# A change to a kernel

A Trainium2 kernel in Tile. Each change is traced through the code before it is run; then its result is given, and at the end why.

## The inputs

From the reference program:

~~~python
D_MODEL = 1024
BATCH = 1
SEQ = 128
DEPTH = 1
DEC_BATCH = 1
DEC_SEQ = 512
PAST_LEN = 128
GRID_W = 64
HEAD_DIM = 64
RW_HEADS = 8
RW_WIDTH = RW_HEADS * HEAD_DIM
NA_HEADS = 8
NA_WIDTH = NA_HEADS * HEAD_DIM
LORA_DECAY = 64
LORA_ICLR = 64
LORA_GATE = 128
NA_ROWS = 8
NA_COLS = 16
NA_QCOLS = 16
NA_KCOLS = 32
Q_BLOCK = 128
FF_HIDDEN = -(-8 * D_MODEL // (3 * 256)) * 256
RW_COLS = 3 * RW_WIDTH + 2 * LORA_DECAY + 2 * LORA_ICLR + LORA_GATE
NA_IN_COLS = 3 * NA_WIDTH
IN_COLS = RW_COLS + NA_IN_COLS + 2 * D_MODEL
RW_SPLITS = (RW_WIDTH, 2 * RW_WIDTH, 3 * RW_WIDTH,
             3 * RW_WIDTH + 2 * LORA_DECAY,
             3 * RW_WIDTH + 2 * LORA_DECAY + 2 * LORA_ICLR)
IN_SPLITS = (RW_COLS, RW_COLS + NA_IN_COLS, RW_COLS + NA_IN_COLS + D_MODEL)
RMS_EPS = 1e-6
GN_EPS = 64e-5
L2_EPS = 1e-12
NEG_INF = -1e30
kernel_name = "hybrid_rwkv7_natten_prefix_step"
~~~

The reference program's inputs, by name, type and shape:

~~~text
x_prompt: float32 [1, 128, 1024]
x_sample: float32 [1, 512, 1024]
state_rwkv: float32 [1, 1, 2, 8, 64, 64]
cache_na_k: float32 [1, 1, 128, 8, 64]
cache_na_v: float32 [1, 1, 128, 8, 64]
c: float32 [1, 1024]
c_ctx: float32 [1024]
norm1_g: float32 [1, 1024]
norm2_g: float32 [1, 1024]
w_ada: float32 [1, 1024, 6144]
b_ada: float32 [1, 6144]
w_in: float32 [1, 1024, 5504]
shift_mu: float32 [1, 2, 1920]
rw_w0: float32 [1, 2, 512]
rw_w_up: float32 [1, 2, 64, 512]
rw_a0: float32 [1, 2, 512]
rw_a_up: float32 [1, 2, 64, 512]
rw_g_up: float32 [1, 128, 512]
rw_k_k: float32 [1, 512]
rw_k_a: float32 [1, 512]
rw_r_k: float32 [1, 8, 64]
rw_ln_g: float32 [1, 512]
rw_ln_b: float32 [1, 512]
na_q_g: float32 [1, 64]
na_k_g: float32 [1, 64]
na_rpb: float32 [1, 8, 15, 31]
w_o_rwkv: float32 [1, 512, 1024]
w_o_na: float32 [1, 512, 1024]
w_out: float32 [1, 1024, 1024]
ffn_w1: float32 [1, 1024, 2816]
ffn_w3: float32 [1, 1024, 2816]
ffn_w2: float32 [1, 2816, 1024]
~~~

## The kernel

This version passes the check below. Parts that the changes do not touch are left out, as marked.

~~~python
from contextlib import ExitStack
import concourse.bass as bass
import concourse.tile as tile
from concourse import mybir
from concourse._compat import with_exitstack
F32 = mybir.dt.float32
F32R = mybir.dt.float32r
AF = mybir.ActivationFunctionType
ALU = mybir.AluOpType
PSUM = bass.MemoryType.PSUM
DRAM = bass.MemoryType.DRAM
P = 128
NT = 640
NS = 512
H2 = 320
DEC_C = 0.6065306597126334
# ... lines 17 to 27 stand in the diff
for _n, _w in (("mu0", 15), ("mu1", 15), ("w0", 8), ("a0", 8), ("kk", 4), ("ka", 4), ("rk", 4),
               ("lg", 4), ("lb", 4), ("qg", 1), ("kg", 1), ("n1", 8), ("n2", 8), ("bada", 48),
               ("c", 16)):
    CO[_n] = _o
# ... lines 32 to 35 left out
for _n, _w in (("ident", 128), ("blkj", 128), ("blk1", 128), ("strict", 64), ("incl", 64),
               ("blk2", 2), ("sel", 2), ("scan", 640), ("nam", 96)):
    KO[_n] = _o
    _o += _w
NCONST = _o
def V(ap, dims, off=0):
# ... lines 42 to 48 stand in the diff
    def open_pool(stack, name, bufs=1, space=None):
# ... lines 50 to 58 stand in the diff
        cn[0] += 1
        return f"{s}_{cn[0]}"
    K = cp.tile([P, NCONST], F32, name="K")
    C = cp.tile([P, NCOL], F32, name="C")
    sp.dma_start(C, cols)
    def kc(n, w, rows=slice(0, P)):
        return K[rows, KO[n]:KO[n] + w]
    def col(n, i=0, rows=slice(0, P)):
        return C[rows, CO[n] + i:CO[n] + i + 1]
    ident = kc("ident", 128)
# ... lines 69 to 78 stand in the diff
    def split(hi, lo, src):
        act.copy(hi, src)
        dve.tensor_tensor(out=lo, in0=src, in1=hi.bitcast(F32), op=ALU.subtract)
    def feat_gen(ps, chunk, act_hl, nk, t0, t1, width=128, wcol=0, k0=0):
        hi, lo = chunk
        xh, xl = act_hl
        n = 0
        for kt in range(nk):
            a = kt * width + wcol
            for (w, x) in ((hi, xh), (hi, xl), (lo, xh)):
                pe.matmul(ps[:, :t1 - t0], w[:, a:a + 128], x[:, k0 + kt, t0:t1],
                          start=n == 0, stop=n == 3 * nk - 1)
                n += 1
                yield
    def feat_mm(*args, **kw):
        for _ in feat_gen(*args, **kw):
            pass
    halves = ((0, H2), (H2, NT))
# ... lines 97 to 100 left out
    act.activation(ct_, cc, AF.Tanh, scale=0.5)
    dve.scalar_tensor_tensor(out=ct_, in0=ct_, scalar=1.0, in1=cc, op0=ALU.add, op1=ALU.mult)
    dve.tensor_scalar(out=cs[:, :, 0:2], in0=ct_, scalar1=0.5, scalar2=None, op0=ALU.mult)
    adr = dp.tile([2, 6144], F32, name="adr")
    tna_d = dp.tile([8, P, NT], F32, name="tna_d")
# ... lines 106 to 112 stand in the diff
        sp.dma_start(w, w_ada[kt * 128:(kt + 1) * 128, g * 2048:(g + 1) * 2048])
        return w
    def ada_mm(ps, w, kt):
        for j in range(4):
            pe.matmul(ps[32 * j:32 * j + 32, :], cs[:, kt, :], w[:, j * 512:(j + 1) * 512],
                      start=kt == 0, stop=kt == 7)
    mhalf = cp.tile([P, 16], F32, name="mhalf")
    pool.memset(mhalf, -0.5)
    def rms_rstd(pl, ssq, n, scale, eps, bufs=2):
# ... lines 122 to 128 left out
        act.activation(sq, x, AF.Square, accum_out=ssq)
# ... lines 130 to 133 left out
    def tok_block(pp, lhs_hl, chunks, kts, toks, tag="acc", bufs=5):
        pss = {i: pp.tile([P, 512], F32, tag=tag, bufs=bufs, name=nm("acc")) for i in toks}
        xh, xl = lhs_hl
        last = len(kts) - 1
        for ci, src in enumerate(chunks):
            hi, lo = wload(src)
            for k in range(2):
                ki = 2 * ci + k
                kt = kts[ki]
                for i in toks:
                    ts_ = slice(i * 128, (i + 1) * 128)
                    for n, (x, w) in enumerate(((xh, hi), (xl, hi), (xh, lo))):
                        pe.matmul(pss[i], x[:, kt, ts_], w[:, k * 512:(k + 1) * 512],
                                  start=ki == 0 and n == 0, stop=ki == last and n == 2)
        return pss
# ... lines 149 to 152 left out
    def derived():
# ... lines 154 to 157 left out
        dve.tensor_scalar(out=D[:, dhw0:dhw0 + 16], in0=C[:, CO["w0"]:CO["w0"] + 16], scalar1=0.5,
                          scalar2=None, op0=ALU.mult)
        dve.tensor_scalar(out=D[:, dhka:dhka + 4], in0=C[:, CO["ka"]:CO["ka"] + 4], scalar1=0.5,
                          scalar2=None, op0=ALU.mult)
        dve.tensor_scalar(out=D[:, dka1:dka1 + 4], in0=C[:, CO["ka"]:CO["ka"] + 4], scalar1=-0.5,
                          scalar2=1.0, op0=ALU.mult, op1=ALU.add)
        dve.tensor_scalar(out=D[:, dhrk:dhrk + 4], in0=C[:, CO["rk"]:CO["rk"] + 4], scalar1=0.5,
                          scalar2=None, op0=ALU.mult)
# ... lines 166 to 174 stand in the diff
    def hilo(n):
        return [hp.tile([P, 8, NT], F32R, tag=f"hp{i}", bufs=1, name=f"{n}{i}") for i in range(2)]
    hh, hl = hilo("h")
    with ExitStack() as s0:
        sb = open_pool(s0, "p0")
        pp = open_pool(s0, "pp0", bufs=4, space=PSUM)
# ... lines 181 to 197 left out
                ps = pp.tile([P, 512], F32, tag="tp", name=nm("xt"))
# ... lines 199 to 204 left out
        pc = pp.tile([P, 512], F32, tag="tp", name="pc")
        for q in range(4):
            pe.transpose(pc[:, q * 128:(q + 1) * 128], rows[:, q * 128:(q + 1) * 128], ident)
        A = sb.tile([P, 8, 2], F32, name="A")
# ... lines 209 to 215 left out
        for kt in range(8):
            t = sb.tile([P, NT], F32, tag="ht", bufs=2, name=nm("ht"))
            for g, (a, b) in enumerate(((0, 512), (512, NT))):
                act.activation(hh[:, kt, a:b], xT[:, kt, a:b], AF.Identity, bias=B[:, kt, g:g + 1],
                               scale=A[:, kt, g:g + 1])
# ... lines 221 to 224 left out
        U = usb.tile([P, 643], F32, tag=utag, bufs=ubufs, name=nm("U"))
# ... lines 226 to 242 left out
    def proj_shift(ci, out, ps_, usb, utag, ubufs):
        for _ in proj_gen(ci, out, ps_, usb, utag, ubufs, wload(w_rw[ci])):
            pass
    with ExitStack() as s1:
        sb = open_pool(s1, "p1")
# ... lines 248 to 272 left out
                    pst = pp.tile([P, 512], F32, tag="tp", name=nm("kc"))
# ... lines 274 to 295 left out
                    pst = pp.tile([P, 512], F32, tag="tp", name=nm("qt"))
# ... lines 297 to 321 left out
        with ExitStack() as s1b:
# ... lines 323 to 393 left out
            def mm1():
                return pp.tile([P, 512], F32, tag="mm", name=nm("mm"))
            def ada_gen():
                for g in (1, 2):
# ... lines 398 to 408 left out
                    for j in range(4):
                        b = 4 * g + j
                        sp.dma_start(adr[:, b * 512:(b + 1) * 512], rb[32 * j:32 * j + 2, :])
                    yield
            ada = ada_gen()
            def ada_some(n):
                for _ in range(n):
# ... lines 416 to 426 stand in the diff
            proj_shift(0, rt_, mm1, tb, "U", 2)
            ada_some(ADA)
            proj_shift(8, vp0[:, 64:704], mm1, tb, "U", 2)
            ada_some(18)
    with ExitStack() as s3:
        sb = open_pool(s3, "p3")
        pp = open_pool(s3, "pp3", bufs=2, space=PSUM)
        Nt = sb.tile([P, 64, 20], F32, name="Nt")
        Rt = sb.tile([P, 20, 64], F32, name="Rt")
        AKR = sb.tile([P, 2, 10, 3, 64], F32, name="AKR")
        Gr = sb.tile([P, 2, 10, 2, 64], F32, name="Gr")
        TOK = sb.tile([P, 2, 10, 2, 64], F32, name="TOK")
        ZSV = sb.tile([P, 10, 2, 2, 64], F32, name="ZSV")
        pool.memset(Nt, 0.0)
        pool.memset(Rt, 0.0)
        vp1 = sb.tile([P, 768], F32, name="vp1")
# ... lines 443 to 445 left out
            pool.memset(vp[d][:, 704:768], 0.0)
        v = vp0[:, 64:704]
        def t640(tag, bufs):
            return sb.tile([P, 643], F32, tag=tag, bufs=bufs, name=nm(tag))[:, :NT]
# ... lines 450 to 456 stand in the diff
            return ptile("fl")
        def tpps():
            return ptile("tp")
# ... lines 460 to 462 left out
            return ptile("Y")
        def c64(ap, d=0):
            if d == 0:
                return V(ap, [[64, 10], [1, 64]])
            return V(ap, [[-64, 10], [-1, 64]], 639)
        def inv_sqrt_bcast(sqt, scale, eps, ps_):
            ps = ps_()
            for i in range(5):
                pe.matmul(ps[:, 2 * i:2 * i + 2], sqt[:, i * 128:(i + 1) * 128], kc("blk2", 2),
                          start=True, stop=True)
            yield
            r = sb.tile([P, 10], F32, tag="r10", bufs=2, name=nm("r10"))
            dve.tensor_scalar(out=r, in0=ps[:, :10], scalar1=scale, scalar2=eps, op0=ALU.mult,
                              op1=ALU.add)
            pool.tensor_tensor(out=r, in0=r, in1=mhalf[:, :10], op=ALU.pow)
            yield
            act.copy(c64(sqt), V(r[:, :], [[1, 10], [0, 64]]))
            yield
            pa, pb = ps_(), ps_()
            for i in range(5):
                o = pa[:, i * 128:(i + 1) * 128] if i < 4 else pb[:, :128]
                pe.transpose(o, sqt[:, i * 128:(i + 1) * 128], ident)
            yield
            return pa, pb
        groups = (((0, 4), (4, 8), (8, 10)), ((2, 6), (6, 10), (0, 2)))
        def chunk_of(d, s):
            return s if d == 0 else (s + 2) % 10
        hrows = (slice(0, 64), slice(64, 128))
        def f5():
# ... lines 492 to 526 stand in the diff
                        else:
                            act.activation(dst[:, (1 - hf) * H2:(2 - hf) * H2],
# ... lines 529 to 534 stand in the diff
                                       op0=ALU.mult, op1=ALU.add)
                yield
                NK = sb.tile([P, 2, NT], F32, tag="nk5", bufs=1, name=nm("NK"))
                act.activation(NK[:, 1, :], ta, AF.Identity, scale=dcol(dhka, ct), bias=dcol(dka1, ct))
# ... lines 539 to 549 stand in the diff
                S.BK.append(BK)
                for h in range(2):
                    rr = hrows[h]
                    dve.scalar_tensor_tensor(out=BK[rr, :, h, :], in0=c64(NK[rr, 0, :]), scalar=-0.5,
# ... lines 554 to 562 left out
        def bonus(ct, S):
# ... lines 564 to 566 left out
            for hf in range(2):
                hs_ = slice(hf * H2, (hf + 1) * H2)
# ... lines 569 to 572 left out
        def akr(S, d):
            for h in range(2):
                rr = hrows[h]
# ... lines 576 to 579 left out
        def gram(S, d, gi, h):
            c0, c1 = groups[d][gi]
            n = c1 - c0
            own, oth = hrows[h], hrows[1 - h]
# ... lines 584 to 611 left out
        def btok(S, d, gi, h):
            c0, c1 = groups[d][gi]
            n = c1 - c0
            own = hrows[h]
# ... lines 616 to 620 left out
        def main(ct, S):
            for d in range(2):
                akr(S, d)
            for d in range(2):
                for gi in range(3):
                    for h in range(2):
                        gram(S, d, gi, h)
                        yield
                        vtok(S, d, gi, h)
                        yield
                    bd(S, d, gi)
            for d in range(2):
                for gi in range(3):
                    for h in range(2):
                        btok(S, d, gi, h)
                        yield
        def inv(ct, S):
            RL = sb.tile([P, 40, 32], F32, tag="nk5", bufs=1, name=nm("RL"))[:, :32, :]
            dve.transpose(RL, V(Nt[:, 0, :], [[20, 32], [1, 32]]))
            pool.affine_select(out=RL, in_=RL, pattern=[[1, 32], [-1, 32]], compare_op=ALU.is_gt,
                               fill=0.0, base=0, channel_multiplier=0)
            pool.memset(V(RL[:, 0, :], [[33, 32]]), 1.0)
            yield 2.5
            for s in range(1, 31):
# ... lines 645 to 650 left out
                dve.tensor_tensor(out=dst, in0=dst, in1=prv, op=ALU.add)
                yield 0.37 + n * s / 480
            RT = V(f5()[:, :], [[32, 32], [1, 32]])
# ... lines 654 to 660 stand in the diff
            for g in range(2):
                ph = tpps()
                phs.append(ph)
# ... lines 664 to 685 left out
        def chain(ct, S):
# ... lines 687 to 689 left out
            Y = {}
            for s in range(8):
                if s in (0, 4):
                    Y[0] = pp.tile([P, 512], F32, tag="Y", bufs=2, name=nm("Y"))
                if s == 0:
                    Y[1] = pp.tile([P, 512], F32, tag="Y", bufs=2, name=nm("Y"))
                items = [(s, d, chunk_of(d, s), d) for d in range(2)]
                if s < 2:
                    items += [(8 + s, d, chunk_of(d, 8 + s), 2 + d) for d in range(2)]
# ... lines 699 to 712 stand in the diff
                    if s < 7:
                        pool.tensor_tensor(out=zd[own, 0:2, :], in0=ZSV[own, s, :, h, :],
                                           in1=V(Dt[own, 0, :], [[12, 2], [0, 64]], s), op=ALU.mult)
                    if s == 0:
                        pool.memset(zd[own, 2:4, :], 0.0)
# ... lines 718 to 744 stand in the diff
                    for (sl, d, c, g) in todo:
# ... lines 746 to 752 stand in the diff
                            dve.tensor_tensor(out=V(ZSV[own, 1, 0, h, :], [[2048, 2], [128, 2], [1, 64]]),
                                              in0=V(px[own, :], [[128, 2], [64, 2], [1, 64]]),
                                              in1=V(zd[own, 0, :], [[128, 2], [64, 2], [1, 64]]), op=ALU.add)
                        else:
                            dve.tensor_tensor(out=ZSV[own, s + 1, :, h, :],
                                              in0=V(px[own, :], [[64, 2], [1, 64]]),
                                              in1=zd[own, 0:2, :], op=ALU.add)
                    if s == 1:
# ... lines 761 to 773 stand in the diff
                                      in1=V(Y[1][:, :], [[-1, 128]], 255), op=ALU.add)
                elif s == 3:
                    act.copy(y[:, 0:256], Y[0][:, 0:256])
                    act.copy(y[:, 256:512], V(Y[0][:, :], [[-1, 256]], 511))
                elif s == 7:
                    dve.tensor_tensor(out=y[:, 256:512], in0=y[:, 256:512], in1=Y[0][:, 0:256], op=ALU.add)
                    dve.tensor_tensor(out=y[:, 0:256], in0=y[:, 0:256],
# ... lines 781 to 787 stand in the diff
                pe.matmul(ps[:, :H2], kc("blkj", 128), y[:, hs_], start=True, stop=True)
                act.copy(yc[:, hs_], ps[:, :H2])
                act.activation(ysq[:, hs_], ps[:, :H2], AF.Square)
                yield
            pa, pb = yield from inv_sqrt_bcast(ysq, 1.0 / 64, 64e-5, chps)
            dve.tensor_tensor(out=yc[:, :512], in0=yc[:, :512], in1=pa[:, :512], op=ALU.mult)
            dve.tensor_tensor(out=yc[:, 512:], in0=yc[:, 512:], in1=pb[:, :128], op=ALU.mult)
            act.activation(yc, yc, AF.Identity, scale=col("lg", ct), bias=col("lb", ct))
            yield
            dve.tensor_tensor(out=yc, in0=yc, in1=S.bv, op=ALU.add)
            yield
# ... lines 799 to 805 stand in the diff
                yield
            if ct < 3:
                sp.dma_start(orw_d[ct], yc)
        def gate_gen(i, w):
            dst = trw_d[i] if i < 8 else tna_d[i - 8]
            for (a, b) in halves:
                t = sb.tile([P, H2], F32, tag="fl", bufs=2, name=nm("fl"))
# ... lines 813 to 815 left out
                sp.dma_start(dst[:, a:b], t)
        def o_load():
            o.extend(hilo("o"))
            for q in (4, 5, 6, 7, 0, 1, 2):
# ... lines 820 to 827 stand in the diff
            for c2 in range(2):
                c8 = 2 * cp + c2
                for (a, b) in halves:
                    t = sb.tile([P, H2], F32, tag="fl", bufs=2, name=nm("fl"))
                    sp.dma_start(t, tna_d[c8, :, a:b])
                    ps = flps()
# ... lines 834 to 849 stand in the diff
                while len(ws) < min(i + 2, len(units)):
                    ws.append(wload(units[len(ws)][0], pool))
                yield from units[i][1](ws[i])
        stage = [0, 0]
# ... lines 854 to 866 stand in the diff
                acc += rate * w
                for _ in range(int(acc)):
                    next(fill, None)
                acc -= int(acc)
                for i, (o_, r) in enumerate(others):
                    oacc[i] += r * w
                    while oacc[i] >= 1:
                        next(o_, None)
                        oacc[i] -= 1
            drain(fill)
        def state(ct):
            for h in range(2):
                own = hrows[h]
                sp.dma_start(ZSV[own, 0, :, h, :], stt[own, ct, :, :])
                pool.memset(ZSV[own, 8, :, h, :], 0.0)
        ms = tc.manual_schedule(engines=MANUAL) if MANUAL else ExitStack()
# ... lines 883 to 909 stand in the diff
    G = xpool.tile([P, 2, 1024], F32, name="G")
    m2 = xpool.tile([P, 8, 2], F32, name="m2")
    s2 = xpool.tile([P, 8, 2], F32, name="s2")
    def load_gate(b):
        ad = adr[:, :]
        for g in range(2):
            sp.dma_start(G[:, g, :], bass.AP(ad.tensor, ad.offset + g * 6144 + b * 512, [[0, P], [1, 1024]]))
    def add_gated(sb, ps, i, n, sl):
        g = 0 if i < 4 else 1
# ... lines 919 to 924 stand in the diff
        ml = ob.tile([P, 8, NT], F32R, name="ml")
# ... lines 926 to 951 stand in the diff
        sp.dma_start(arow, adr[:, 6 * 512:10 * 512])
        pc = pp.tile([P, 512], F32, tag="tp", name=nm("pc"))
        for kt in range(16):
            pe.transpose(pc[:, 2 * kt:2 * kt + 2], arow[:, kt * 128:(kt + 1) * 128], K[0:2, KO["ident"]:KO["ident"] + 2])
        dve.tensor_copy(s2, V(pc[:, :], [[2, 8], [1, 2]]))
        dve.tensor_scalar(out=m2, in0=V(pc[:, :], [[2, 8], [1, 2]], 16), scalar1=1.0, scalar2=None,
                          op0=ALU.add)
# ... lines 959 to 966 stand in the diff
                g = 0 if i < 4 else 1
                xn = tok_norm(sb, x2[i])
                for q in range(2):
                    ps = pp.tile([P, 512], F32, tag="tp", name=nm("xt"))
# ... lines 971 to 974 left out
                    for k in range(4):
                        kt = 4 * q + k
                        src = ps[:, k * 128:(k + 1) * 128]
                        if k < 2:
                            act.activation(t[:, k, :], src, AF.Identity, scale=m2[:, kt, g:g + 1],
                                           bias=s2[:, kt, g:g + 1])
# ... lines 981 to 1005 stand in the diff
                                             op1=ALU.mult)
                    dve.scalar_tensor_tensor(out=a, in0=a, scalar=0.5, in1=p3[:, :n], op0=ALU.mult,
                                             op1=ALU.mult)
                    split(uh[:, fi, a0:b0], ul[:, fi, a0:b0], a)
            nf = len(fts[part])
            for n in range(2):
                base = (0 if part == 0 else 12) + n * (6 if part == 0 else 5)
                pss = tok_block(pp, (uh, ul), [w2[base + q] for q in range(nf // 2)], list(range(nf)), range(5))
                for i in range(5):
                    sl = slice(n * 512, (n + 1) * 512)
# ... lines 1016 to 1019 left out
def _consts():
# ... lines 1021 to 1041 left out
    for ty, (j, band) in enumerate(((0, 0), (1, 8), (3, 32))):
        qc = 16 * j + np.arange(P)[:, None] // 8
        ws = np.clip(qc - 8, 0, 48)
        kk = band + np.arange(32)[None, :]
# ... lines 1046 to 1048 left out
def _layout(x):
# ... lines 1050 to 1058 left out
    parts = dict(mu0=cols(mu[0]), mu1=cols(mu[1]), w0=cols(x["rw_w0"][0]), a0=cols(x["rw_a0"][0]),
                 kk=cols(x["rw_k_k"][0]), ka=cols(x["rw_k_a"][0]), rk=cols(x["rw_r_k"][0]),
# ... lines 1061 to 1069 left out
    def coltiles(w, cb=128):
# ... lines 1071 to 1075 left out
    a["w_rw"] = hd([coltiles(w[:, :1920]), coltiles(w[:, 3456:])])
    a["w_qkv"] = pairs(w[:, 1920:3456], 512)
    a["w_o"] = hd([coltiles(x["w_o_rwkv"][0], 256), coltiles(x["w_o_na"][0], 256)])
    a["w_out"] = pairs(x["w_out"][0], 512)
# ... lines 1080 to 1088 stand in the diff
    a["rpbp"] = np.pad(x["na_rpb"][0][:, ::-1, ::-1].reshape(-1), 16)
    a["kgrow"] = x["na_k_g"]
    return {n: np.ascontiguousarray(v) for n, v in a.items()}
_OUTS = [(P, 1024), (NS, 1024), (4, P, 2, 64), (P, 512), (P, 512)]
def _build(arrays):
    import concourse.bacc as _bacc
    nc = _bacc.Bacc("TRN2", target_bir_lowering=False, num_devices=1)
    args = [nc.dram_tensor(f"in_{n}_dram", v.shape, mybir.dt.from_np(v.dtype), kind="ExternalInput").ap()
            for n, v in arrays.items()]
    args += [nc.dram_tensor(f"out_{i}_dram", s, F32, kind="ExternalOutput").ap()
# ... lines 1099 to 1102 left out
def kernel(**inputs):
# ... lines 1104 to 1107 left out
    yp, ys, st, k, v = (r.results[0][f"out_{i}_dram"] for i in range(len(_OUTS)))
    st = st.reshape(4, 2, 64, 2, 64).transpose(3, 0, 1, 4, 2).reshape(1, 1, 2, 8, 64, 64)
    return (yp.reshape(1, P, 1024), ys.reshape(1, NS, 1024), st,
            k.reshape(1, 1, P, 8, 64), v.reshape(1, 1, P, 8, 64))
~~~

## The check

Each version is built for the chip and then run in the instruction-level simulator with its race detector on. The run must end, and the outputs must be finite and agree with the reference within bounds. A version can fail by a data race, a semaphore race, a deadlock, NaN or inf, wrong values, a read of memory that it has not written, or a refusal by the build. The simulator fills memory that was never written with NaN and refuses most reads of bytes that still belong to an earlier tile. Tile gives a tile its slot at its first write; tiles of one tag take their slots in the order in which the code first writes them, while other ready work may be reordered; a deadlock over slots is found when the kernel is built. The race detector takes semaphore waits and drains, with what follows from them, as order. Queue order serves between TensorE's matmuls and transposes, except in the row-tile case below; on another engine it does not order a compute instruction's write after an earlier compute instruction's read, whatever the distance. It also counts as data races, when nothing orders them, two engines on one PSUM bank and 32-partition quadrant, reads included; two matmuls from different row tiles of one tiling mode into one bank and quadrant; and two Pool instructions in which different Q7 cores both read or both write the same 16 partitions, the cores being counted from each operand's start partition. A wait on an engine's compute instruction covers its earlier compute instructions. Most reads of SBUF or PSUM bytes last written under another tensor's name are refused, padding included.

## Change 1, to the kernel above

~~~diff
--- before.py
+++ after.py
@@ -17,11 +17,13 @@
 NFT = 22
 WST = 2
 ADA = 6
-FILL = ("k1", "g0 g1 g2 g3", "r1 v1", "k2", "g4 g5 g6 g7", "r2 v2", "k3", "g8 g9 g10 g11", "r3 v3",
-        "g12", "g13 g14 g15", "o0 o1", "o2 o3")
+XL, MT, FA = 3, 4, 3
 TCARGS = dict(schedule_with_timeline_sim=True)
-RP = 1.0
-IW, CW = 29.9, 31
+PRM = dict(
+    fill=("g0 g1", "g2", "r1 v1 k1", "g3 g4", "g5", "r2 v2 k2", "g6 g7", "g8", "r3 v3 k3", "g9 g10",
+          "g11", "g12 g13", "g14 g15 o0 o1 o2", "o3 w0 w1", "w2 w3"),
+    pw=40, mw=36, iw=29.9, cw=31, ew=9, og=0.5, bg=0.1, rp=1.0,
+    pb=0, mb=24, ib=0, cb=0, x0e="d", ze="dd", y2=1, y1=1, h1=0.8, h2=1.3, h3=1, h4=1)
 MANUAL = {mybir.EngineType.PE}
 CO = {}
 _o = 0
@@ -42,7 +44,7 @@
     return bass.AP(ap.tensor, ap.offset + off, [list(ap.ap[0])] + [list(d) for d in dims])
 @with_exitstack
 def body(ctx: ExitStack, tc: tile.TileContext, xs, xp, cols, consts, w_ada, b_row, w_rw, w_qkv,
-         w_o, w_out, w13, w2, wup, aup, gup, stt, ck, cv, rpbp, kgrow,
+         w_o, w_out, w13, w2, lup, stt, ck, cv, rpbp, kgrow,
          y_p, y_s, o_st, o_k, o_v):
     nc = tc.nc
     pe, act, dve, pool, sp = nc.tensor, nc.scalar, nc.vector, nc.gpsimd, nc.sync
@@ -50,9 +52,14 @@
         if space is None:
             return stack.enter_context(tc.tile_pool(name=name, bufs=bufs, reuse_waits="tile"))
         return stack.enter_context(tc.tile_pool(name=name, bufs=bufs, reuse_waits="tile", space=space))
+    def right_pool(stack, name):
+        return stack.enter_context(tc.tile_pool(name=name, bufs=1, reuse_waits="tile", side="right"))
     cp = open_pool(ctx, "cp")
-    wp = open_pool(ctx, "wp")
-    hp = open_pool(ctx, "hp")
+    hstack = ExitStack()
+    hp = right_pool(hstack, "hp")
+    wpool = []
+    def weights(st, *bufs):
+        wpool.append((open_pool(st, nm("wp")),) + bufs)
     dp = open_pool(ctx, "dp", space=DRAM)
     cn = [0]
     def nm(s):
@@ -69,10 +76,11 @@
     def idh(h):
         return K[64 * h:64 * h + 64, KO["ident"] + 64 * h:KO["ident"] + 64 * h + 64]
     def wload(src, eng=None):
-        st = wp.tile([P, 1024], F32, tag="wst", bufs=WST, name=nm("wst"))
+        pl, nst, nhl = wpool[-1]
+        st = pl.tile([P, 1024], F32, tag="wst", bufs=nst, name=nm("wst"))
         sp.dma_start(st, src)
-        hi = wp.tile([P, 1024], F32R, tag="whi", bufs=2, name=nm("whi"))
-        lo = wp.tile([P, 1024], F32R, tag="wlo", bufs=2, name=nm("wlo"))
+        hi = pl.tile([P, 1024], F32R, tag="whi", bufs=nhl, name=nm("whi"))
+        lo = pl.tile([P, 1024], F32R, tag="wlo", bufs=nhl, name=nm("wlo"))
         act.copy(hi, st)
         (eng or dve).tensor_tensor(out=lo, in0=st, in1=hi.bitcast(F32), op=ALU.subtract)
         return hi, lo
@@ -106,7 +114,8 @@
     trw_d = dp.tile([8, P, NT], F32, name="trw_d")
     ona_d = dp.tile([4, P, NT], F32, name="ona_d")
     orw_d = dp.tile([3, P, NT], F32, name="orw_d")
-    mna_d = dp.tile([8, P, NT], F32, name="mna_d")
+    m_d = [dp.tile([P, NT], F32, name=f"m_d{i}") for i in range(8)]
+    mna_d = [dp.tile([P, NT], F32, name=f"mna_d{i}") for i in range(8)]
     vn_d = dp.tile([NS, 512], F32, name="vn_d")
     def ada_load(pl, g, kt, bufs):
         w = pl.tile([P, 2048], F32, tag="wa", bufs=bufs, name=nm("wa"))
@@ -166,9 +175,11 @@
         dve.tensor_scalar(out=D[:, dqg:dqg + 1], in0=col("qg"), scalar1=0.125, scalar2=None,
                           op0=ALU.mult)
     hs = ExitStack()
+    weights(ctx, WST, 2)
     kp = open_pool(hs, "kp")
     o = []
-    lor = kp.tile([P, 3, NT], F32, name="lor")
+    LX = [[kp.tile([P, NT], F32R, name=f"lx{i}{d}") for d in range(2)] for i in range(2)]
+    lg_ = kp.tile([P, NT], F32, name="lg_")
     rt_ = kp.tile([P, NT], F32, name="rt_")
     kt_ = kp.tile([P, NT], F32, name="kt_")
     vp0 = kp.tile([P, 768], F32, name="vp0")
@@ -416,11 +427,23 @@
                     next(ada, None)
             for i in range(3):
                 ada_some(ADA)
-                proj_shift(12 + i, lor[:, i, :], mm1, tb, "U", 2)
-            act.activation(lor[:, 0, :], lor[:, 0, :], AF.Tanh)
-            act.activation(lor[:, 2, :], lor[:, 2, :], AF.Tanh, scale=0.5)
-            dve.tensor_scalar(out=lor[:, 2, :], in0=lor[:, 2, :], scalar1=0.5, scalar2=0.5,
-                              op0=ALU.mult, op1=ALU.add)
+                lr = lg_ if i == 2 else tb.tile([P, NT], F32, tag="lr", bufs=1, name=nm("lr"))
+                proj_shift(12 + i, lr, mm1, tb, "U", 2)
+                if i == 2:
+                    act.activation(lr, lr, AF.Tanh, scale=0.5)
+                    dve.tensor_scalar(out=lr, in0=lr, scalar1=0.5, scalar2=0.5, op0=ALU.mult, op1=ALU.add)
+                    continue
+                if i == 0:
+                    act.activation(lr, lr, AF.Tanh)
+                ls = tb.tile([P, NT], F32, tag="ls", bufs=1, name=nm("ls"))
+                lh = tb.tile([P, NT], F32R, tag="lh", bufs=1, name=nm("lh"))
+                for d in range(2):
+                    sp.dma_start(ls[64 * d:64 * d + 64, :], lr[64 - 64 * d:128 - 64 * d, :])
+                act.copy(lh, ls)
+                for d in range(2):
+                    rr, ro = slice(64 * d, 64 * d + 64), slice(64 - 64 * d, 128 - 64 * d)
+                    act.copy(LX[i][d][rr, :], lr[rr, :])
+                    dve.tensor_tensor(out=LX[i][d][ro, :], in0=ls[ro, :], in1=lh[ro, :].bitcast(F32), op=ALU.subtract)
             ada_some(ADA)
             proj_shift(4, kt_, mm1, tb, "U", 2)
             ada_some(ADA)
@@ -450,7 +473,7 @@
         def pre_t():
             return t640("pre", 4)
         def out_t():
-            return t640("out", 3)
+            return t640("out", 2)
         def ptile(tag):
             return pp.tile([P, 512], F32, tag=tag, bufs=2, name=nm(tag))
         def flps():
@@ -492,35 +515,33 @@
             return sb.tile([P, 1280], F32, tag="f5", bufs=2, name=nm("f5"))
         class Ct:
             pass
+        def prep_load(ct, S):
+            upw = sb.tile([P, 4, 128], F32, tag="upw", bufs=1, name=nm("upw"))
+            sp.dma_start(V(upw[:, 0, :], [[1, 512]]), lup[ct, :, 0:512])
+            S.gup = sb.tile([P, 128], F32, tag="gup", bufs=2, name=nm("gup"))
+            sp.dma_start(S.gup, lup[ct, :, 512:640])
+            S.uh = sb.tile([P, 4, 128], F32R, tag="uh", bufs=1, name=nm("uh"))
+            S.ul = sb.tile([P, 2, 128], F32R, tag="ul", bufs=1, name=nm("ul"))
+            act.copy(S.uh, upw)
+            for d in range(2):
+                rr = hrows[d]
+                pool.tensor_tensor(out=S.ul[rr], in0=V(upw[rr, d, :], [[256, 2], [1, 128]]),
+                                   in1=V(S.uh[rr, d, :], [[256, 2], [1, 128]]).bitcast(F32), op=ALU.subtract)
         def prep(ct, S):
-            S.upw = sb.tile([P, 3, 128], F32, tag="upw", bufs=2, name=nm("upw"))
-            for i, w in enumerate((wup, aup, gup)):
-                sp.dma_start(S.upw[:, i, :], w[:, ct * 128:(ct + 1) * 128])
             S.Dt = sb.tile([P, 2, 10], F32, tag="Dt", bufs=2, name=nm("Dt"))
             S.bv = sb.tile([P, NT], F32, tag="bv", bufs=2, name=nm("bv"))
             S.P65 = [sb.tile([P, 10, 65], F32, tag="P65", bufs=2, name=nm("P65")) for _ in range(2)]
             S.BK = []
-            for d in range(2):
-                pool.memset(S.P65[d][:, :, 0:1], 1.0)
-            sqt = pre_t()
-            act.activation(sqt, kt_, AF.Square, scale=col("kk", ct))
-            yield
-            pa, pb = yield from inv_sqrt_bcast(sqt, 1.0, 1e-12, tpps)
-            S.kk = kk = sb.tile([P, NT], F32, tag="kk", bufs=1, name=nm("kk"))
-            dve.scalar_tensor_tensor(out=kk[:, :512], in0=kt_[:, :512], scalar=col("kk", ct),
-                                     in1=pa[:, :512], op0=ALU.mult, op1=ALU.mult)
-            dve.scalar_tensor_tensor(out=kk[:, 512:], in0=kt_[:, 512:], scalar=col("kk", ct),
-                                     in1=pb[:, :128], op0=ALU.mult, op1=ALU.mult)
-            yield
-            for d in range(2):
+            def lora(d, tw, ta):
                 drows = slice(64 * d, 64 * d + 64)
-                P65 = S.P65[d]
-                tw, ta = pre_t(), pre_t()
                 for (wi, bias, dst) in ((0, dcol(dhw0, 4 * d + ct), tw), (1, dcol(dha0, 4 * d + ct), ta)):
                     for hf in range(2):
                         ps = tpps()
-                        pe.matmul(ps[:, :H2], S.upw[drows, wi, :], lor[drows, wi, hf * H2:(hf + 1) * H2],
-                                  start=True, stop=True)
+                        x = LX[wi][d]
+                        pe.matmul(ps[:, :H2], S.uh[:, 2 * wi + d, :], x[:, hf * H2:(hf + 1) * H2],
+                                  start=True, stop=False)
+                        pe.matmul(ps[:, :H2], S.ul[drows, wi, :], x[drows, hf * H2:(hf + 1) * H2],
+                                  start=False, stop=True)
                         if d == 0:
                             act.activation(dst[:, hf * H2:(hf + 1) * H2], ps[:, :H2], AF.Tanh,
                                            bias=bias, scale=0.5)
@@ -529,6 +550,38 @@
                                            V(ps[:, :], [[-1, H2]], H2 - 1), AF.Tanh,
                                            bias=bias, scale=0.5)
                         yield
+            sqt = pre_t()
+            act.activation(sqt, kt_, AF.Square, scale=col("kk", ct))
+            yield
+            ps = tpps()
+            for i in range(5):
+                pe.matmul(ps[:, 2 * i:2 * i + 2], sqt[:, i * 128:(i + 1) * 128], kc("blk2", 2),
+                          start=True, stop=True)
+            yield
+            rk = sb.tile([P, 10], F32, tag="r10", bufs=2, name=nm("r10"))
+            dve.tensor_scalar(out=rk, in0=ps[:, :10], scalar1=1.0, scalar2=1e-12, op0=ALU.mult, op1=ALU.add)
+            pool.tensor_tensor(out=rk, in0=rk, in1=mhalf[:, :10], op=ALU.pow)
+            tt = [(pre_t(), pre_t())]
+            yield from lora(0, *tt[0])
+            act.copy(c64(sqt), V(rk[:, :], [[1, 10], [0, 64]]))
+            yield
+            pa, pb = tpps(), tpps()
+            for i in range(5):
+                o_ = pa[:, i * 128:(i + 1) * 128] if i < 4 else pb[:, :128]
+                pe.transpose(o_, sqt[:, i * 128:(i + 1) * 128], ident)
+            yield
+            S.kk = kk = sb.tile([P, NT], F32, tag="kk", bufs=1, name=nm("kk"))
+            dve.scalar_tensor_tensor(out=kk[:, :512], in0=kt_[:, :512], scalar=col("kk", ct),
+                                     in1=pa[:, :512], op0=ALU.mult, op1=ALU.mult)
+            dve.scalar_tensor_tensor(out=kk[:, 512:], in0=kt_[:, 512:], scalar=col("kk", ct),
+                                     in1=pb[:, :128], op0=ALU.mult, op1=ALU.mult)
+            yield
+            for d in range(2):
+                P65 = S.P65[d]
+                if d:
+                    tt.append((pre_t(), pre_t()))
+                    yield from lora(1, *tt[1])
+                tw, ta = tt[d]
                 dve.tensor_scalar(out=tw, in0=tw, scalar1=0.5, scalar2=0.5, op0=ALU.mult, op1=ALU.add)
                 cum = pre_t()
                 dve.tensor_tensor_scan(cum, kc("scan", 640), tw, 0.0,
@@ -539,11 +592,12 @@
                 dve.scalar_tensor_tensor(out=c64(NK[:, 0, :]), in0=c64(ta), scalar=1.0,
                                          in1=c64(S.kk[:, :], d), op0=ALU.add, op1=ALU.mult)
                 yield
-                Pin = pre_t()
+                Pin = tw
                 act.activation(Pin, cum, AF.Exp, scale=DEC_C)
                 dve.tensor_tensor(out=c64(NK[:, 1, :]), in0=c64(NK[:, 1, :]), in1=c64(kt_[:, :], d),
                                   op=ALU.mult)
                 yield
+                pool.memset(P65[:, :, 0:1], 1.0)
                 act.activation(P65[:, :, 1:65], c64(cum), AF.Exp, scale=-DEC_C)
                 act.copy(S.Dt[:, d, :], P65[:, :, 64])
                 BK = V(f5()[:, :], [[128, 10], [64, 2], [1, 64]])
@@ -654,7 +708,7 @@
             dve.transpose(RT, V(RL[:, 0, :], [[1, 32], [32, 32]]))
             T = V(f5()[:, :], [[32, 32], [1, 32]])
             dve.transpose(T, RL)
-            Hs = sb.tile([P, 20, 32], F32, tag="Hs", bufs=1, name=nm("Hs"))
+            Hs = sb.tile([P, 40, 32], F32, tag="nk5", bufs=1, name=nm("Hs"))
             lohi = [(slice(64 * h, 64 * h + 32), slice(64 * h + 32, 64 * h + 64)) for h in range(2)]
             yield 2
             phs = []
@@ -699,14 +753,24 @@
                 ng = len(items)
                 def ycol(sl, d):
                     return (d * 256 + (sl % 4) * 64) if sl < 8 else (d * 128 + (sl - 8) * 64)
+                def y1():
+                    for (sl, d, c, g) in items:
+                        for h in range(2):
+                            own = hrows[h]
+                            yt = Y[0] if sl < 8 else Y[1]
+                            yo = ycol(sl, d)
+                            pe.matmul(yt[own, yo:yo + 64], ZSV[own, sl, d, h, :], AKR[own, d, c, 2, :],
+                                      start=sl in (0, 4, 8) and d == 0, stop=False)
                 px = chps()
                 for (sl, d, c, g) in items:
                     for h in range(2):
                         pe.matmul(px[hrows[h], g * 64:g * 64 + 64], AKR[:, d, c, h, :],
                                   ZSV[:, sl, d, h, :], start=True, stop=True)
-                yield
+                if PRM["y1"]:
+                    y1()
+                yield PRM["h1"]
                 x0 = sb.tile([P, 4, 64], F32, tag="x0", bufs=2, name=nm("x0"))
-                dve.tensor_copy(x0[:, :ng, :], V(px[:, :], [[64, ng], [1, 64]]))
+                (act.copy if PRM["x0e"] == "a" else dve.tensor_copy)(x0[:, :ng, :], V(px[:, :], [[64, ng], [1, 64]]))
                 zd = sb.tile([P, 4, 64], F32, tag="zd", bufs=2, name=nm("zd"))
                 for h in range(2):
                     own = hrows[h]
@@ -718,27 +782,30 @@
                     elif s == 1:
                         pool.tensor_tensor(out=zd[own, 2:4, :], in0=ZSV[own, 9, :, h, :],
                                            in1=V(Dt[own, 0, :], [[2, 2], [0, 64]], 9), op=ALU.mult)
-                for (sl, d, c, g) in items:
-                    for h in range(2):
-                        own = hrows[h]
-                        yt = Y[0] if sl < 8 else Y[1]
-                        yo = ycol(sl, d)
-                        pe.matmul(yt[own, yo:yo + 64], ZSV[own, sl, d, h, :], AKR[own, d, c, 2, :],
-                                  start=sl in (0, 4, 8) and d == 0, stop=False)
+                if not PRM["y1"]:
+                    y1()
                 px = chps()
                 for (sl, d, c, g) in items:
                     for h in range(2):
                         own = hrows[h]
                         pe.matmul(px[own, g * 64:g * 64 + 64], Rt[own, 2 * sl + d, :],
                                   x0[own, g, :], start=True, stop=True)
-                yield
+                yield PRM["h2"]
                 for h in range(2):
                     own = hrows[h]
+                    zc = act.copy if PRM["ze"][h] == "a" else dve.tensor_copy
                     if s < 2:
-                        dve.tensor_copy(V(ZSV[own, s, 0, h, :], [[2048, 2], [128, 2], [1, 64]]),
+                        zc(V(ZSV[own, s, 0, h, :], [[2048, 2], [128, 2], [1, 64]]),
                                         V(px[own, :], [[128, 2], [64, 2], [1, 64]]))
                     else:
-                        dve.tensor_copy(ZSV[own, s, :, h, :], V(px[own, :], [[64, 2], [1, 64]]))
+                        zc(ZSV[own, s, :, h, :], V(px[own, :], [[64, 2], [1, 64]]))
+                def y2():
+                    for (sl, d, c, g) in items:
+                        for h in range(2):
+                            yt = Y[0] if sl < 8 else Y[1]
+                            yo = ycol(sl, d)
+                            pe.matmul(yt[hrows[h], yo:yo + 64], ZSV[:, sl, d, h, :], Gr[:, d, c, h, :],
+                                      start=False, stop=sl in (3, 7, 9) and d == 1)
                 todo = [i for i in items if i[0] != 7]
                 if todo:
                     px = chps()
@@ -746,7 +813,9 @@
                         for h in range(2):
                             pe.matmul(px[hrows[h], g * 64:g * 64 + 64], TOK[:, d, c, h, :],
                                       ZSV[:, sl, d, h, :], start=True, stop=True)
-                    yield
+                    if PRM["y2"]:
+                        y2()
+                    yield PRM["h3"]
                     for h in range(2):
                         own = hrows[h]
                         if s == 0:
@@ -761,13 +830,9 @@
                         dve.tensor_tensor(out=zf, in0=V(px[:, :], [[64, 2], [1, 64]], 128),
                                           in1=zd[:, 2:4, :], op=ALU.add)
                         sp.dma_start(o_st[ct], zf)
-                for (sl, d, c, g) in items:
-                    for h in range(2):
-                        yt = Y[0] if sl < 8 else Y[1]
-                        yo = ycol(sl, d)
-                        pe.matmul(yt[hrows[h], yo:yo + 64], ZSV[:, sl, d, h, :], Gr[:, d, c, h, :],
-                                  start=False, stop=sl in (3, 7, 9) and d == 1)
-                yield
+                if not (PRM["y2"] and todo):
+                    y2()
+                    yield PRM["h4"]
                 if s == 1:
                     act.copy(y[:, 512:640], Y[1][:, 0:128])
                     dve.tensor_tensor(out=y[:, 512:640], in0=y[:, 512:640],
@@ -781,7 +846,8 @@
                                       in1=V(Y[0][:, :], [[-1, 256]], 511), op=ALU.add)
         def out(ct, S):
             y = S.y
-            yc, ysq = out_t(), out_t()
+            yc = out_t()
+            ysq = sb.tile([P, 2, NT], F32, tag="nk5", bufs=1, name=nm("ysq"))[:, 0, :]
             for hf in range(2):
                 ps = chps()
                 hs_ = slice(hf * H2, (hf + 1) * H2)
@@ -799,7 +865,7 @@
             for hf in range(2):
                 hs_ = slice(hf * H2, (hf + 1) * H2)
                 ps = chps()
-                pe.matmul(ps[:, :H2], S.upw[:, 2, :], lor[:, 2, hs_], start=True, stop=True)
+                pe.matmul(ps[:, :H2], S.gup, lg_[:, hs_], start=True, stop=True)
                 dve.tensor_tensor(out=yc[:, hs_], in0=ps[:, :H2], in1=yc[:, hs_], op=ALU.mult)
                 if ct == 3:
                     split(o[0][:, 3, hs_], o[1][:, 3, hs_], yc[:, hs_])
@@ -820,8 +886,8 @@
                 t = sb.tile([P, 643], F32, tag="pre", bufs=4, name=nm("ot"))[:, :NT]
                 sp.dma_start(t, orw_d[q] if q < 4 else ona_d[q - 4])
                 act.copy(o[0][:, q, :], t)
-                pool.tensor_tensor(out=o[1][:, q, :], in0=t, in1=o[0][:, q, :].bitcast(F32),
-                                   op=ALU.subtract)
+                (dve if q % 2 else pool).tensor_tensor(out=o[1][:, q, :], in0=t, in1=o[0][:, q, :].bitcast(F32),
+                                                       op=ALU.subtract)
         def ona_gen(cp, w):
             if not o:
                 o_load()
@@ -834,16 +900,32 @@
                     yield from feat_gen(ps, w, o, 4, a, b, width=256, wcol=128 * c2, k0=4)
                     dve.scalar_tensor_tensor(out=t, in0=t, scalar=1.0, in1=ps[:, :b - a], op0=ALU.add,
                                              op1=ALU.mult)
-                    sp.dma_start(mna_d[c8, :, a:b], t)
+                    sp.dma_start(mna_d[c8][:, a:b], t)
+        def orw_gen(cp, w):
+            for c2 in range(2):
+                c8 = 2 * cp + c2
+                for (a, b) in halves:
+                    t = sb.tile([P, H2], F32, tag="fl", bufs=2, name=nm("fl"))
+                    sp.dma_start(t, trw_d[c8, :, a:b])
+                    m = pre_t()[:, :H2]
+                    sp.dma_start(m, mna_d[c8][:, a:b])
+                    ps = flps()
+                    yield from feat_gen(ps, w, o, 3, a, b, width=256, wcol=128 * c2)
+                    dve.scalar_tensor_tensor(out=t, in0=t, scalar=1.0, in1=ps[:, :b - a], op0=ALU.add,
+                                             op1=ALU.mult)
+                    pool.tensor_tensor(out=m, in0=m, in1=t, op=ALU.add)
+                    sp.dma_start(m_d[c8][:, a:b], m)
         def unit(g):
             i = int(g[1:])
+            if g[0] == "w":
+                return w_o[i], lambda w: orw_gen(i, w)
             if g[0] == "o":
                 return w_o[4 + i], lambda w: ona_gen(i, w)
             if g[0] == "g":
                 return w_rw[15 + i], lambda w: gate_gen(i, w)
             ci, dst = {"k": (4 + i, kt_), "r": (i, rt_), "v": (8 + i, v)}[g[0]]
             return w_rw[ci], lambda w: proj_gen(ci, dst, flps, sb, "pre", 4, w)
-        units = [unit(g) for stage in FILL for g in stage.split()]
+        units = [unit(g) for stage in PRM["fill"] for g in stage.split()]
         ws = []
         def filler(first, n):
             for i in range(first, first + n):
@@ -854,13 +936,15 @@
         def drain(g):
             for _ in g:
                 pass
-        def weave(gen, total, others=()):
-            n = len(FILL[stage[0]].split())
+        def weave(gen, total, burst=0, others=()):
+            n = len(PRM["fill"][stage[0]].split())
             fill = filler(stage[1], n)
             stage[0] += 1
             stage[1] += n
-            rate = 48.5 * n / total
+            rate = max(48.5 * n - burst, 0) / total
             acc = 0.0
+            for _ in range(burst):
+                next(fill, None)
             oacc = [0.0 for _ in others]
             for w in gen:
                 w = 1.0 if w is None else w
@@ -883,27 +967,28 @@
         with ms:
             act.copy(vp1[:, 64:704], V(v, [[-1, 640]], 639))
             S = Ct()
-            drain(prep(0, S))
+            prep_load(0, S)
+            weave(prep(0, S), PRM["pw"], PRM["pb"])
             og = iter(())
             for ct in range(4):
                 bg = bonus(ct, S)
-                weave(main(ct, S), 36, ((og, 0.5), (bg, 0.1)))
+                weave(main(ct, S), PRM["mw"], PRM["mb"], ((og, PRM["og"]), (bg, PRM["bg"])))
                 drain(og)
                 drain(bg)
-                weave(inv(ct, S), IW)
+                weave(inv(ct, S), PRM["iw"], PRM["ib"])
                 state(ct)
                 if ct < 3:
+                    act.copy(vp1[:, 64:704], V(v, [[-1, 640]], 639))
                     S2 = Ct()
+                    prep_load(ct + 1, S2)
                     pg = prep(ct + 1, S2)
                 else:
                     S2, pg = None, iter(())
-                weave(chain(ct, S), CW, ((pg, RP),))
+                weave(chain(ct, S), PRM["cw"], PRM["cb"], ((pg, PRM["rp"]),))
                 drain(pg)
-                if ct < 3:
-                    act.copy(vp1[:, 64:704], V(v, [[-1, 640]], 639))
                 og = out(ct, S)
                 S = S2
-            weave(og, 9)
+            weave(og, PRM["ew"])
     hs.close()
     xpool = open_pool(ctx, "xpool")
     x2 = [xpool.tile([P, 1024], F32, name=f"x2_{i}") for i in range(5)]
@@ -919,6 +1004,7 @@
         tt = sb.tile([P, 512], F32, tag="tt", bufs=2, name=nm("tt"))
         dve.tensor_tensor(out=tt, in0=ps, in1=G[:, g, sl], op=ALU.mult)
         dve.tensor_tensor(out=x2[i][:, sl], in0=x2[i][:, sl], in1=tt, op=ALU.add)
+    h2stack = ctx.enter_context(ExitStack())
     with ExitStack() as s4:
         ob = open_pool(s4, "p4m")
         mh = ob.tile([P, 8, NT], F32R, name="mh")
@@ -926,26 +1012,29 @@
         with ExitStack() as s4a:
             sb = open_pool(s4a, "p4a")
             pp = open_pool(s4a, "pp4a", bufs=3, space=PSUM)
+            wr = w_o[0:4, :, 768:1024].rearrange("c p n -> p c n")
+            wo = wload(wr)
             for i in range(5):
                 sp.dma_start(x2[i], xs[i * 128:(i + 1) * 128, :] if i < 4 else xp)
-            for cpair in range(4):
-                wo = wload(w_o[cpair])
-                for c2 in range(2):
-                    c8 = 2 * cpair + c2
-                    m = sb.tile([P, NT], F32, tag="m", bufs=2, name=nm("m"))
-                    t = sb.tile([P, NT], F32, tag="t", bufs=2, name=nm("t"))
-                    sp.dma_start(m, mna_d[c8])
-                    sp.dma_start(t, trw_d[c8])
-                    for (a, b) in halves:
-                        ps = pp.tile([P, 512], F32, tag="tp", name=nm("pw"))
-                        feat_mm(ps, wo, o, 4, a, b, width=256, wcol=128 * c2)
-                        dve.scalar_tensor_tensor(out=t[:, a:b], in0=t[:, a:b], scalar=1.0,
-                                                 in1=ps[:, :b - a], op0=ALU.add, op1=ALU.mult)
-                        dve.tensor_tensor(out=m[:, a:b], in0=m[:, a:b], in1=t[:, a:b], op=ALU.add)
-                        split(mh[:, c8, a:b], ml[:, c8, a:b], m[:, a:b])
-        h2h, h2l = hilo("h2")
+            for c8 in range(8):
+                m = sb.tile([P, NT], F32, tag="m", bufs=MT, name=nm("m"))
+                t = sb.tile([P, NT], F32, tag="t", bufs=MT, name=nm("t"))
+                sp.dma_start(m, m_d[c8])
+                sp.dma_start(t, trw_d[c8])
+                for (a, b) in halves:
+                    ps = pp.tile([P, 512], F32, tag="tp", name=nm("pw"))
+                    feat_mm(ps, wo, o, 1, a, b, wcol=128 * c8, k0=3)
+                    dve.scalar_tensor_tensor(out=t[:, a:b], in0=t[:, a:b], scalar=1.0,
+                                             in1=ps[:, :b - a], op0=ALU.add, op1=ALU.mult)
+                    dve.tensor_tensor(out=m[:, a:b], in0=m[:, a:b], in1=t[:, a:b], op=ALU.add)
+                    act.copy(mh[:, c8, a:b], m[:, a:b])
+                    pool.tensor_tensor(out=ml[:, c8, a:b], in0=m[:, a:b], in1=mh[:, c8, a:b].bitcast(F32),
+                                       op=ALU.subtract)
+        hstack.close()
+        h2p = right_pool(h2stack, "h2p")
+        h2 = [[h2p.tile([P, 8, w], F32R, name=f"h2{g}{i}") for i in range(2)] for g, w in ((0, 384), (1, 256))]
         sb = open_pool(s4, "p4")
-        pp = open_pool(s4, "pp4", bufs=2, space=PSUM)
+        pp = open_pool(ctx, "pp4", bufs=3, space=PSUM)
         load_gate(4)
         dve.tensor_scalar(out=G, in0=G, scalar1=0.5, scalar2=None, op0=ALU.mult)
         arow = sb.tile([2, 2048], F32, name="arow")
@@ -959,8 +1048,7 @@
         dve.tensor_tensor(out=m2, in0=m2, in1=V(C[:, :], [[1, 8], [0, 2]], CO["n2"]), op=ALU.mult)
         for toks in ((0, 1, 2), (3, 4)):
             for n in range(2):
-                pss = tok_block(pp, (mh, ml), [w_out[4 * n + q] for q in range(4)], list(range(8)), toks,
-                                bufs=6)
+                pss = tok_block(pp, (mh, ml), [w_out[4 * n + q] for q in range(4)], list(range(8)), toks)
                 for i in toks:
                     add_gated(sb, pss[i], i, n, slice(n * 512, (n + 1) * 512))
             for i in toks:
@@ -981,25 +1069,30 @@
                         else:
                             dve.tensor_scalar(out=t[:, k, :], in0=src, scalar1=m2[:, kt, g:g + 1],
                                               scalar2=s2[:, kt, g:g + 1], op0=ALU.mult, op1=ALU.add)
-                    split(h2h[:, 4 * q:4 * q + 4, i * 128:(i + 1) * 128],
-                          h2l[:, 4 * q:4 * q + 4, i * 128:(i + 1) * 128], t)
+                    gi, o_ = (0, i * 128) if i < 3 else (1, i * 128 - 384)
+                    split(*[h2[gi][p_][:, 4 * q:4 * q + 4, o_:o_ + 128] for p_ in range(2)], t)
     with ExitStack() as s5:
         sb = open_pool(s5, "p5")
-        pp = open_pool(s5, "pp5", bufs=3, space=PSUM)
         load_gate(10)
         fts = [list(range(0, 12)), list(range(12, 22))]
         for part in range(2):
             uh = sb.tile([P, 12, NT], F32R, tag="uh", bufs=1, name=nm("uh"))
             ul = sb.tile([P, 12, NT], F32R, tag="ul", bufs=1, name=nm("ul"))
-            for fi, ft in enumerate(fts[part]):
+            tk = ((0, 384), (384, NT))
+            order = [(fi, tk) for fi in range(len(fts[part]))]
+            if part == 0:
+                order[:FA] = [(fi, (r,)) for r in tk for fi in range(FA)]
+            for oi, (fi, ranges) in enumerate(order):
+                tag, nb = ("acc", 5) if part == 0 and oi < FA else ("tp", 3)
+                ft = fts[part][fi]
                 w1 = wload(w13[2 * ft])
                 w3 = wload(w13[2 * ft + 1])
-                for (a0, b0) in ((0, 384), (384, NT)):
+                for (a0, b0) in ranges:
                     n = b0 - a0
-                    p1 = pp.tile([P, 512], F32, tag="mm", name=nm("f1"))
-                    feat_mm(p1, w1, (h2h, h2l), 8, a0, b0)
-                    p3 = pp.tile([P, 512], F32, tag="mm", name=nm("f3"))
-                    feat_mm(p3, w3, (h2h, h2l), 8, a0, b0)
+                    p1 = pp.tile([P, 512], F32, tag=tag, bufs=nb, name=nm("f1"))
+                    feat_mm(p1, w1, h2[a0 > 0], 8, 0, n)
+                    p3 = pp.tile([P, 512], F32, tag=tag, bufs=nb, name=nm("f3"))
+                    feat_mm(p3, w3, h2[a0 > 0], 8, 0, n)
                     a = sb.tile([P, 384], F32, tag="a", bufs=3, name=nm("a"))[:, :n]
                     act.activation(a, p1[:, :n], AF.Tanh, scale=0.5)
                     dve.scalar_tensor_tensor(out=a, in0=a, scalar=1.0, in1=p1[:, :n], op0=ALU.add,
@@ -1080,9 +1173,9 @@
     a["w13"] = np.stack([coltiles(x["ffn_w1"][0]), coltiles(x["ffn_w3"][0])], 1).reshape(2 * NFT, P, 1024)
     f2 = x["ffn_w2"][0]
     a["w2"] = hd([pairs(f2[:1536], 512), pairs(f2[1536:], 512)])
-    a["wup"] = x["rw_w_up"][0].reshape(P, 512)
-    a["aup"] = x["rw_a_up"][0].reshape(P, 512)
-    a["gup"] = x["rw_g_up"][0]
+    up = [np.concatenate([w[0, d]] * 2) for w in (x["rw_w_up"], x["rw_a_up"]) for d in range(2)]
+    up.append(x["rw_g_up"][0])
+    a["lup"] = np.stack(up, 1).reshape(P, 5, 4, 128).transpose(2, 0, 1, 3).reshape(4, P, 640)
     a["stt"] = x["state_rwkv"][0, 0].reshape(2, 4, 2, 64, 64).transpose(2, 4, 1, 0, 3).reshape(P, 4, 2, 64)
     a["ck"] = x["cache_na_k"][0, 0].reshape(P, 512)
     a["cv"] = x["cache_na_v"][0, 0].reshape(P, 512)
~~~

### Trace

1. Hunks in the diff's order.
- Constants: `FILL`, `RP`, `IW`, `CW` give way to `PRM`; `XL, MT, FA = 3, 4, 3`.
- Signature: `wup, aup, gup` become `lup`.
- Pools: `hp` moves to a right-side pool; `wpool` replaces `wp`.
- `wload` takes its pool and buffer counts from `wpool[-1]`.
- DRAM: `m_d` (8 new tiles), and `mna_d` becomes a list.
- `kp`: four F32R `LX` tiles and `lg_` replace `lor`.
- Projection: the LoRA inputs are split into hi and lo halves; new tags lr, ls, lh.
- Tag out goes from 3 to 2 buffers.
- `prep_load` and `lora` appear; `prep` is reordered; `Pin = tw`.
- `Hs` and `ysq` move to tag nk5.
- `chain`: `y1`/`y2` placement and engine selection.
- `out`: reads `S.gup` and `lg_`.
- `o_load` alternates engines; `orw_gen` and unit letter w are new.
- `weave` gets `burst`; the main sequence gains one weave, and the vp1 copy moves.
- Phase 4: the projection reduces to chunk 3; `h2` is in two token groups; `pp4` stays open into phase 5.
- Phase 5: `order` and the tags acc/tp.
- Host layout of `lup`.

2. Host `lup` against its device reads. `up` holds w d0, w d1, a d0, a d1, gate, each [128, 512]. Stacked on axis 1, reshaped to (128, 5, 4, 128) and transposed (2, 0, 1, 3), this gives (4, 128, 640). Columns 0:512 are four 128-wide blocks in the order 2*wi+d, which `S.uh[:, 2 * wi + d, :]` uses; columns 512:640 are the gate. `S.ul[rr]` takes `V(upw[rr, d, :], [[256, 2], [1, 128]])`, blocks d and d+2, so `S.ul[drows, wi, :]` is block 2*wi+d. The indices agree.

3. Does `LX` hold hi and lo of the same rows? For d=0, `ls[0:64]` is lr[64:128] and `ls[64:128]` is lr[0:64]. `LX[i][0][0:64]` is the rounded lr[0:64]; `LX[i][0][64:128]` is ls minus lh there, the residue of lr[0:64]. d=1 mirrors it. The weights are doubled over both halves, so the K=128 matmul sums W_hi·x_hi and W_hi·x_lo; the K=64 matmul adds W_lo·x_hi. Every row of `LX` is written. The DMA lands both halves of `ls` before `act.copy(lh, ls)`. The accumulation uses `start=True, stop=False` then `start=False, stop=True` over one output of all 128 partitions. By the Trainium skill's PSUM page the first clears the bits of that bank and its written quadrants, and the second adds. The pair is one 128-row tile and one 64-row tile, not two row tiles of one mode. Closed.

4. Slots in `prep`. Tag pre has 4. sqt, tw0 and ta0 are live through `lora(0)`; sqt is last read by the transposes before cum. Then tw0, ta0, cum are three, and `Pin = tw` opens no fourth. tw1 and ta1 are opened once the d=0 pass has ended. In the chains that weave `prep`, the fillers are gates (tag fl), so no U tile competes for pre. tpps has 2: blk2's tile is read before `lora` takes the next ones, and pa/pb are read before the next call. Closed.

5. Tag nk5, one slot: NK, RL, Hs, ysq. Each allocates 1280 fp32. `pg` is drained before `og` is built, and `og` is drained before `inv`. RL's last printed reads are the two transposes into RT and T, before Hs. Lines 664 to 685 are left out, so whether RL is read later is open; nothing printed does so.

6. `gup` has 2 slots: `out(ct)` runs inside main(ct+1) and is drained before `prep_load(ct+2)`. `uh`, `ul` and `upw` have 1 each, and `prep(ct)` is drained before `prep_load(ct+1)`. Moving r1, v1, k1 to inv(0): rt_, kt_ and v are read in prep, bonus and main, all drained before inv(0). The vp1 copy follows inv(0)'s v1 and precedes main(1). Closed.

7. `chain`: at s=0, `y1` follows the px matmuls and reads ZSV slot s, already written by `state` or by the preceding stage. `y2` follows the ZSV rewrite and precedes the `Y` copies at s=1 and s=3. At s=7, todo is empty, so `not (PRM["y2"] and todo)` holds and `y2` runs then. Each s runs it once. Closed.

8. Do all fill stages run? `weave` takes one entry each call: `n = len(PRM["fill"][stage[0]].split())`, `stage[0] += 1`, and it drains only that filler. The entries are:
- 0 "g0 g1", 1 "g2", 2 "r1 v1 k1", 3 "g3 g4", 4 "g5", 5 "r2 v2 k2", 6 "g6 g7", 7 "g8"
- 8 "r3 v3 k3", 9 "g9 g10", 10 "g11", 11 "g12 g13", 12 "g14 g15 o0 o1 o2", 13 "o3 w0 w1", 14 "w2 w3".

That is 15 entries and 33 units. The calls are one for prep(0), then main, inv, chain for ct 0 to 3, which is 12, then `weave(og, PRM["ew"])`: 14 calls. By hand: prep(0) takes 0, main(0) takes 1, inv(0) takes 2, chain(0) takes 3; inv(2) takes 8; main(3) takes 10, chain(3) takes 12, and the last takes 13. For comparison, the old `FILL` had 13 entries for 12+1 calls, so the count method holds. Entry 14 is never taken: the next line is `hs.close()`.

9. Could the prefetch run w2? `while len(ws) < min(i + 2, len(units))` calls only `wload` for unit 31 while unit 30 (w1) runs; it never reaches `units[i][1](ws[i])` for i=31. Hence `orw_gen(2, w)` and `orw_gen(3, w)` never execute.

10. What do they own? The only printed writer of `m_d` is `sp.dma_start(m_d[c8][:, a:b], m)` with `c8 = 2 * cp + c2`. cp 0 and 1 give c8 0 to 3; c8 4 to 7 have no write. Phase 4a runs `for c8 in range(8)` with `sp.dma_start(m, m_d[c8])`. At c8=4 it reads a DRAM tile that nothing has written under any name. `m_d` is new, declared only in this diff, and its users (`orw_gen` and this loop) stand fully printed, so no omitted line fills it. Tile assigns storage at first write, so this tile has none. If the read went on, its NaN fill would enter m, then mh and ml, and every output token.

11. Remaining places. `wr` picks rows kt=3 of each column pair, giving 4×256 columns, and `wcol=128 * c8` with `k0=3` matches. Its source is [128, 4, 256] against the `st` tile [128, 1024]; element counts agree, while whether the DMA builder accepts unequal ranks is not settled by printed lines. PSUM in phases 4 and 5 is acc 5 plus tp 3, 8 banks. In phase 5, `order[:FA]` becomes six entries covering fi 0 to 2 in both ranges, and `h2[a0 > 0]` has widths 384 and 256, so columns 0:n fit.

12. Ranking. The missing stage is certain on every schedule: four `m_d` tiles are read without any writer. The rank question on `wr` and the unseen RL reads are only possible. The forecast is a refused read of never-written memory at `m_d[4]`, with NaN in the outputs as the second form of the same fault.

Verdict before the run: it reads memory that it has not written, or goes out of bounds (chance of passing: 4 in 100).

### Result

The version produced NaN or inf.

~~~text
NonfiniteError: m_d4_81 has 81920 nan elements, 100%
~~~

## Trying a fix

Steps 8 to 10 found this fault. `m_d4_81` is `m_d[4]`; its 81920 NaN elements are 128 x 640, the whole tile, matching units w2 and w3 never being taken from entry 14. A repair must place both units in a stage that one of the fourteen `weave` calls takes.

~~~diff
--- before.py
+++ after.py
@@ -22,5 +22,5 @@
 PRM = dict(
     fill=("g0 g1", "g2", "r1 v1 k1", "g3 g4", "g5", "r2 v2 k2", "g6 g7", "g8", "r3 v3 k3", "g9 g10",
-          "g11", "g12 g13", "g14 g15 o0 o1 o2", "o3 w0 w1", "w2 w3"),
+          "g11", "g12 g13", "g14 g15 o0 o1 o2", "o3 w0 w1 w2 w3"),
     pw=40, mw=36, iw=29.9, cw=31, ew=9, og=0.5, bg=0.1, rp=1.0,
     pb=0, mb=24, ib=0, cb=0, x0e="d", ze="dd", y2=1, y1=1, h1=0.8, h2=1.3, h3=1, h4=1)
~~~

The fill now has fourteen entries for fourteen calls, still 33 units in the same order. The last `weave` drains o3 and w0 to w3, so `m_d[0]` to `m_d[7]` are written before phase 4a. The w units read only chunks 0 to 2 of `o`, not the chunk 3 that `out(3)` produces, and reuse the fl and pre slots in turn. Remaining risk is a fault in phase 4 or 5 that the NaN hid, or a race reported later. Chance of passing: 85 in 100.

The patched version passed the check.

The pass confirms that fourteen entries for fourteen calls let all 33 units run, and this check found no phase 4 or 5 fault behind the NaN; it does not confirm the pacing, and the patched version was not run on a chip. The patch cures the fault, adds no order beyond need, and keeps the change whole. It gives up only the separate last stage: five units now share the final `weave`. The try said that a repair must place both units in a stage that one of the fourteen calls takes. That was too strict: by the code, a fifteenth `weave` call before `hs.close()` would take the last entry too (not run).

## Why change 1 failed

The rule comes from the code: each `weave` call consumes one entry and drains that entry's units alone, so an entry beyond the last call is dropped silently. Before the change 13 entries met 13 calls, and phase 4a read `mna_d`, whose writers o0 to o3 were all in taken entries. A chip would be harmed too: by the code, half of the gated sum would be built on whatever those DRAM bytes held (not run).

The trace in hindsight. The forecast was right about the cause and the tile; the form it named first, a refusal as never-written memory, was wrong. Steps 8 to 10 decided it, and their counts hold.

Step 10 is false in "Tile assigns storage at first write, so this tile has none": the message shows that the tile had storage to be read. Step 12 is false in "a refused read of never-written memory" only as to the form: the message reports NaN in `m_d4_81` itself, and not in the outputs either.

Step 5 left later reads of RL to omitted lines, and step 11 left the rank of `wr` open. The patched version keeps both, and its pass settles them for this check.

To carry over. When work is handed out from a list, one entry per call, and a change touches the entries or the calls, count the two against each other. Then check that each entry's outputs are written before they are read.
